# A change to a kernel

A Trainium2 kernel in Tile. Each change is traced through the code before it is run; then its result is given, and at the end why.

## The inputs

From the reference program:

~~~python
D_MODEL = 2048
BATCH = 1
SEQ = 256
DEPTH = 1
CHUNK = 64
D_MIX = D_MODEL
CONV_WIDTH = D_MIX // 2
CONV_GROUPS = 8
CONV_KERNEL = 31
DN_HEADS = 8
DN_HEAD_DIM = (D_MIX - CONV_WIDTH) // DN_HEADS
DN_WIDTH = DN_HEADS * DN_HEAD_DIM
SHORT_CONV = 4
D_FF = ((8 * D_MODEL // 3 + 255) // 256) * 256
N_MOD = 9
EPS = 1e-6
IN_SPLITS = [CONV_WIDTH, CONV_WIDTH, DN_WIDTH, DN_WIDTH, DN_WIDTH, DN_WIDTH, DN_HEADS, DN_HEADS]
IN_COLS = sum(IN_SPLITS)
kernel_name = "hybrid_conv_gdn_macaron_adaln"
_first_inputs = setup_inputs
_narrow_inputs = setup_inputs
~~~

The reference program's inputs, by name, type and shape:

~~~text
x: float32 [1, 256, 2048]
c: float32 [1, 2048]
w_ada: float32 [1, 2048, 18432]
b_ada: float32 [1, 18432]
ffn1_norm: float32 [1, 2048]
ffn1_wg: float32 [1, 2048, 5632]
ffn1_wu: float32 [1, 2048, 5632]
ffn1_wd: float32 [1, 5632, 2048]
mix_norm: float32 [1, 2048]
w_in: float32 [1, 2048, 6160]
w_dw: float32 [1, 31, 1024]
b_dw: float32 [1, 1024]
conv_ln_w: float32 [1, 1024]
conv_ln_b: float32 [1, 1024]
w_short: float32 [1, 4, 3072]
a_log: float32 [1, 8]
dt_bias: float32 [1, 8]
dn_norm_w: float32 [1, 128]
w_out: float32 [1, 2048, 2048]
ffn2_norm: float32 [1, 2048]
ffn2_wg: float32 [1, 2048, 5632]
ffn2_wu: float32 [1, 2048, 5632]
ffn2_wd: float32 [1, 5632, 2048]
final_norm: float32 [2048]
~~~

## The kernel

This version passes the check below.

~~~python
from contextlib import ExitStack, contextmanager
import numpy as np
import concourse.bass as bass
import concourse.tile as tile
from concourse import mybir
F32 = mybir.dt.float32
F32R = mybir.dt.float32r
I32 = mybir.dt.int32
AF = mybir.ActivationFunctionType
ALU = mybir.AluOpType
AX = mybir.AxisListType
P = 128
T = 256
D = 2048
KT = D // P
FF = 5632
FT = FF // P
FH = FT // 2
NH = 8
TAPS = 31
EPS = 1e-6
PARAMS = [
    ("b_ada", 144), ("n1", 16), ("n2", 16), ("n3", 16), ("nf", 16), ("w_dw", 8 * TAPS), ("b_dw", 8),
    ("ln_w", 8), ("ln_b", 8), ("w_short", 96), ("dn_norm", 1), ("a_log", 8), ("dt_bias", 8),
]
CONSTS = [("ident", P), ("upper", P), ("low", P)]
def spans(items):
    at, out = 0, {}
    for name, n in items:
        out[name] = slice(at, at + n)
        at += n
    return out, at
PSPAN, NPRM = spans(PARAMS)
CSPAN, NCST = spans(CONSTS)
class Body:
    def __init__(self, ctx, tc, x, c, prm, cst, e0, w_ada, wa1, gu1, wd1, w_in, w_ba, w_out, gu2, wd2, out):
        nc = tc.nc
        self.nc, self.tc = nc, tc
        self.x_d, self.c_d, self.prm_d, self.cst_d, self.e0_d, self.ada_d = x, c, prm, cst, e0, w_ada
        self.wa1_d, self.w_in_d, self.w_ba_d, self.w_out_d, self.out_d = wa1, w_in, w_ba, w_out, out
        self.gu_d, self.wd_d = (gu1, gu2), (wd1, wd2)
        self.bg, self.credit = [], 0.0
        self.n = 0
        pool = lambda name, bufs, **kw: ctx.enter_context(tc.tile_pool(name=name, bufs=bufs, **kw))
        self.pers = pool("pers", 1)
        self.rawp = pool("rawp", 4)
        self.hip = pool("hip", 3)
        self.lop = pool("lop", 3)
        self.hp = pool("hp", 16)
        self.tmp = pool("tmp", 2)
        self.small = pool("small", 2)
        self.mm = pool("mm", 5, space=bass.MemoryType.PSUM)
        self.aux = pool("aux", 3, space=bass.MemoryType.PSUM)
        self.dram = pool("scr", 1, space=bass.MemoryType.DRAM)
    def nm(self, s):
        self.n += 1
        return f"{s}{self.n}"
    def bank(self, pool=None):
        pool = pool or self.mm
        return pool.tile([P, 512], F32, tag="b", name=self.nm("ps"))
    def tile(self, pool, shape, tag, dtype=F32, **kw):
        return pool.tile(shape, dtype, tag=tag, name=self.nm(tag), **kw)
    def tick(self):
        self.credit += self.rate
        while self.bg and self.credit >= 1.0:
            self.credit -= 1.0
            if next(self.bg[0], None) is None:
                self.bg.pop(0)
    def drain(self):
        while self.bg:
            for _ in self.bg.pop(0):
                pass
    def spread(self, steps, off, step):
        tc = self.tc
        at = tc.cur_priority
        tc.cur_priority = at + off
        for _ in steps:
            tc.cur_priority += step
        end = tc.cur_priority
        tc.cur_priority = at
        return end - at
    def split(self, raw, shape):
        nc = self.nc
        hi = self.tile(self.hip, shape, "hi", F32R)
        nc.scalar.activation(out=hi, in_=raw, func=AF.Copy)
        lo = self.tile(self.lop, shape, "lo", F32R)
        nc.vector.tensor_tensor(out=lo, in0=raw, in1=hi.bitcast(F32), op=ALU.subtract)
        return hi, lo
    def weights(self, src):
        raw = self.tile(self.rawp, [P, 16, P], "raw")
        self.nc.sync.dma_start(out=raw, in_=src)
        for half in range(2):
            yield self.split(raw[:, half * 8:half * 8 + 8, :], [P, 8, P])
            self.tick()
    def mm3(self, out, whi, wlo, rhs, start, stop):
        nc = self.nc
        rhi, rlo = rhs
        nc.tensor.matmul(out, lhsT=whi, rhs=rhi, start=start, stop=False)
        nc.tensor.matmul(out, lhsT=whi, rhs=rlo, start=False, stop=False)
        nc.tensor.matmul(out, lhsT=wlo, rhs=rhi, start=False, stop=stop)
    def rsqrt(self, v, n, tag):
        nc = self.nc
        y = self.tile(self.small, [P, n], tag + "y")
        t = self.tile(self.small, [P, n], tag + "t")
        nc.vector.tensor_scalar(out=t.bitcast(I32), in0=v.bitcast(I32), scalar1=1, scalar2=None,
                                op0=ALU.logical_shift_right)
        nc.vector.tensor_scalar(out=y.bitcast(I32), in0=t.bitcast(I32), scalar1=-1.0, scalar2=1597463007.0,
                                op0=ALU.mult, op1=ALU.add)
        for _ in range(3):
            nc.vector.scalar_tensor_tensor(out=t, in0=y, scalar=-0.5, in1=y, op0=ALU.mult, op1=ALU.mult)
            nc.vector.tensor_tensor(out=t, in0=t, in1=v, op=ALU.mult)
            nc.vector.scalar_tensor_tensor(out=y, in0=t, scalar=1.5, in1=y, op0=ALU.add, op1=ALU.mult)
        return y
    def sq_acc(self, acc, src, first):
        nc = self.nc
        if first:
            nc.scalar.activation(out=acc, in_=src, func=AF.Square)
            return
        sq = self.tile(self.tmp, [P, T], "ht", bufs=3)
        nc.scalar.activation(out=sq, in_=src, func=AF.Square)
        nc.vector.tensor_tensor(out=acc, in0=acc, in1=sq, op=ALU.add)
    def token_rsqrt(self, acc, col):
        nc = self.nc
        ps = self.bank(self.aux)
        for s in range(2):
            nc.tensor.matmul(ps[:, s:s + 1], lhsT=acc[:, s * P:(s + 1) * P], rhs=col, start=True, stop=True)
        v = self.tile(self.small, [P, 2], "nv")
        nc.vector.tensor_scalar(out=v, in0=ps[:, 0:2], scalar1=EPS, scalar2=None, op0=ALU.add)
        r = self.rsqrt(v, 2, "n")
        dg = self.tile(self.tmp, [P, 2, P], "dg", bufs=1)
        for s in range(2):
            nc.vector.tensor_scalar(out=dg[:, s, :], in0=self.ident, scalar1=r[:, s:s + 1], scalar2=None, op0=ALU.mult)
        pb = self.bank(self.aux)
        nc.tensor.matmul(pb[:, 0:T], lhsT=self.ones, rhs=dg, start=True, stop=True)
        rb = self.tile(self.tmp, [P, T], "rb")
        nc.scalar.activation(out=rb, in_=pb[:, 0:T], func=AF.Copy)
        return rb
    def cond(self, pool):
        self.cb = self.tile(pool, [P, D], "cb")
        self.nc.sync.dma_start(out=self.cb, in_=self.c_d.broadcast_to([P, D]))
        self.nc.scalar.activation(out=self.cb, in_=self.cb, func=AF.Silu)
    def ada(self, n):
        nc = self.nc
        w = self.tile(self.rawp, [P, 16, P], "raw").rearrange("p a b -> p (a b)")
        nc.sync.dma_start(out=w, in_=self.ada_d[n])
        nc.vector.tensor_tensor_reduce(out=w, in0=w, in1=self.cb, scale=1.0, scalar=0.0, op0=ALU.mult, op1=ALU.add,
                                       accum_out=self.macc[:, n:n + 1])
    def ada_done(self, which, lo=0, hi=16, norm=None):
        nc = self.nc
        a, b = which * 16 + lo, which * 16 + hi
        m = self.mods[:, a:b]
        nc.vector.tensor_tensor(out=m, in0=self.macc[:, a:b], in1=self.prm[:, a:b], op=ALU.add)
        if norm is not None:
            nc.vector.scalar_tensor_tensor(out=m, in0=m, scalar=1.0, in1=norm[:, lo:hi], op0=ALU.add, op1=ALU.mult)
        elif which in (2, 8):
            nc.vector.tensor_scalar(out=m, in0=m, scalar1=0.5, scalar2=None, op0=ALU.mult)
    def ada_task(self, which, norm=None):
        for k in range(16):
            self.ada(which * 16 + k)
            if k < 15:
                yield 1
        self.ada_done(which, norm=norm)
        yield 1
    def h_make(self, k, rb, scale, shift):
        nc = self.nc
        sh = self.mods[:, shift * 16 + k:shift * 16 + k + 1]
        t = self.tile(self.tmp, [P, T], "ht", bufs=3)
        nc.vector.scalar_tensor_tensor(out=t, in0=self.x[:, k, :], scalar=self.mods[:, scale * 16 + k:scale * 16 + k + 1],
                                       in1=rb, op0=ALU.mult, op1=ALU.mult)
        h = self.tile(self.hp, [P, 2, T], "h", F32R)
        nc.scalar.activation(out=h[:, 0, :], in_=t, func=AF.Identity, bias=sh)
        nc.vector.scalar_tensor_tensor(out=h[:, 1, :], in0=t, scalar=sh, in1=h[:, 0, :].bitcast(F32),
                                       op0=ALU.add, op1=ALU.subtract)
        self.h[k] = h
    def rhs(self, t):
        return t[:, 0, :], t[:, 1, :]
    def put_split(self, dst, src):
        nc = self.nc
        nc.scalar.activation(out=dst[:, 0, :], in_=src, func=AF.Copy)
        nc.vector.tensor_tensor(out=dst[:, 1, :], in0=src, in1=dst[:, 0, :].bitcast(F32), op=ALU.subtract)
    def ffn_evac(self, ps):
        nc = self.nc
        g = self.tile(self.tmp, [P, T], "fg")
        nc.scalar.activation(out=g, in_=ps[:, 0, :], func=AF.Silu)
        nc.vector.tensor_tensor(out=g, in0=g, in1=ps[:, 1, :], op=ALU.mult)
        a = self.tile(self.actp, [P, 2, T], "act", F32R)
        self.put_split(a, g)
        return a
    def residual(self, m, ps, gate, sq=None):
        nc = self.nc
        xm = self.x[:, m, :]
        nc.vector.scalar_tensor_tensor(out=xm, in0=ps, scalar=self.mods[:, gate * 16 + m:gate * 16 + m + 1], in1=xm,
                                       op0=ALU.mult, op1=ALU.add)
        if sq is not None:
            self.sq_acc(sq, xm, m == 0)
    def ffn(self, which, gate, done, sq):
        gu, wd = self.gu_d[which], self.wd_d[which]
        for half in range(2):
            acts = list(done) if half == 0 else []
            for f in range(half * FH + len(acts), (half + 1) * FH):
                ps = self.bank().rearrange("p (g t) -> p g t", g=2)
                self.pair(ps, gu[f, 0], gu[f, 1], f == 0)
                acts.append(self.ffn_evac(ps))
            n = 0
            for ch in range(FH):
                for hi, lo in self.weights(wd[half, ch]):
                    for k in range(8):
                        m, j = divmod(n, FH)
                        if j == 0:
                            ps = self.bank()
                        self.mm3(ps[:, 0:T], hi[:, k, :], lo[:, k, :], self.rhs(acts[j]), j == 0, j == FH - 1)
                        if j == FH - 1:
                            self.residual(m, ps[:, 0:T], gate, sq if half else None)
                        n += 1
    def col_tile(self, ps, src):
        kk = 0
        for hi, lo in self.weights(src):
            for k in range(8):
                self.mm3(ps, hi[:, k, :], lo[:, k, :], self.rhs(self.h[kk]), kk == 0, kk == 15)
                kk += 1
    def pair(self, ps, a, b, together):
        if not together:
            self.col_tile(ps[:, 0, :], a)
            self.col_tile(ps[:, 1, :], b)
            return
        kk = 0
        for wa, wb in zip(self.weights(a), self.weights(b)):
            for k in range(8):
                for g, (hi, lo) in enumerate((wa, wb)):
                    self.mm3(ps[:, g, :], hi[:, k, :], lo[:, k, :], self.rhs(self.h[kk]), kk == 0 and g == 0, kk == 15 and g == 1)
                kk += 1
    def start(self):
        nc, pers = self.nc, self.pers
        self.prm = pers.tile([P, NPRM], F32, name="prm")
        nc.sync.dma_start(out=self.prm, in_=self.prm_d)
        self.cond(self.cbp)
        cst = pers.tile([P, NCST], F32, name="cst")
        nc.sync.dma_start(out=cst, in_=self.cst_d)
        self.ident, self.upper, self.low = (cst[:, CSPAN[n]] for n in ("ident", "upper", "low"))
        self.x = pers.tile([P, KT, T], F32, name="x")
        for q in range(4):
            nc.sync.dma_start(out=self.x[:, 4 * q:4 * q + 4, :], in_=self.x_d[:, 4 * q:4 * q + 4, :])
        self.ones = pers.tile([P, P], F32, name="ones")
        nc.gpsimd.memset(self.ones, 1.0)
        self.col = pers.tile([P, 1], F32, name="col")
        nc.gpsimd.memset(self.col, 1.0 / D)
        self.col2 = pers.tile([P, 1], F32, name="col2")
        nc.gpsimd.memset(self.col2, 2.0 / D)
        self.mods = pers.tile([P, 144], F32, name="mods")
        self.macc = pers.tile([P, 144], F32, name="macc")
        self.norms = {n: self.prm[:, PSPAN[n]] for n in ("n1", "n2", "n3", "nf")}
        self.h = [None] * KT
    def norm_acc(self):
        return self.tile(self.tmp, [P, T], "acc")
    def first(self):
        acc = self.norm_acc()
        for k in range(KT):
            self.sq_acc(acc, self.x[:, k, :], k == 0)
        rb = self.token_rsqrt(acc, self.col)
        banks = [self.bank() for _ in range(5)] + [None] * 3
        for k in range(KT):
            self.ada(16 + k)
            self.ada_done(1, k, k + 1, self.norms["n1"])
            self.ada(k)
            self.ada_done(0, k, k + 1)
            self.h_make(k, rb, 1, 0)
            if k == 0:
                for j in range(5, 8):
                    banks[j] = self.bank(self.aux)
            for jh, (hi, lo) in enumerate(self.weights(self.wa1_d[k])):
                for j in range(4):
                    ps = banks[jh * 4 + j].rearrange("p (g t) -> p g t", g=2)
                    for g in range(2):
                        w = j * 2 + g
                        self.mm3(ps[:, g, :], hi[:, w, :], lo[:, w, :], self.rhs(self.h[k]), k == 0 and g == 0, k == 15 and g == 1)
        return [self.ffn_evac(b.rearrange("p (g t) -> p g t", g=2)) for b in banks]
    def norm_h(self, acc, scale, shift):
        rb = self.token_rsqrt(acc, self.col)
        for k in range(KT):
            self.h_make(k, rb, scale, shift)
    def gates(self):
        nc, mx = self.nc, self.mx
        raw = self.tile(self.rawp, [P, 16, P], "raw").rearrange("p a b -> p (a b)")[:, 0:256].rearrange("p (k c) -> p k c", c=16)
        nc.sync.dma_start(out=raw, in_=self.w_ba_d)
        hi, lo = self.split(raw, [P, 16, 16])
        ps = self.bank(self.aux)
        for k in range(KT):
            self.mm3(ps[0:16, 0:T], hi[:, k, :], lo[:, k, :], self.rhs(self.h[k]), k == 0, k == 15)
        ba = self.tile(self.tmp, [P, T], "ht", bufs=3)
        nc.scalar.activation(out=ba[0:16, :], in_=ps[0:16, 0:T], func=AF.Copy)
        pt = self.bank(self.aux)
        for s in range(2):
            nc.tensor.transpose(out=pt[:, s * 16:(s + 1) * 16], in_=ba[0:16, s * P:(s + 1) * P],
                                identity=self.ident[0:16, 0:16])
        tok = self.tile(mx, [P, 2, 16], "tok")
        nc.vector.tensor_copy(out=tok, in_=pt[:, 0:32].rearrange("p (s c) -> p s c", s=2))
        S = lambda tag: self.tile(mx, [P, 2, 8], tag)
        xa, ex, en, de, sv, s2, po, g = (S(t) for t in ("xa", "ex", "en", "de", "sv", "s2", "po", "g"))
        dt = self.prm[:, PSPAN["dt_bias"]]
        for s in range(2):
            nc.vector.tensor_tensor(out=xa[:, s, :], in0=tok[:, s, 8:16], in1=dt, op=ALU.add)
        nc.scalar.activation(out=ex, in_=xa, func=AF.Abs)
        nc.scalar.activation(out=ex, in_=ex, func=AF.Exp, scale=-1.0)
        nc.vector.tensor_scalar(out=de, in0=ex, scalar1=2.0, scalar2=None, op0=ALU.add)
        nc.vector.reciprocal(out=de, in_=de)
        nc.vector.tensor_tensor(out=sv, in0=ex, in1=de, op=ALU.mult)
        nc.vector.tensor_tensor(out=s2, in0=sv, in1=sv, op=ALU.mult)
        nc.vector.tensor_scalar(out=po, in0=s2, scalar1=1.0 / 15, scalar2=1.0 / 13, op0=ALU.mult, op1=ALU.add)
        for d in (11, 9, 7, 5, 3, 1):
            nc.vector.tensor_tensor(out=po, in0=po, in1=s2, op=ALU.mult)
            nc.vector.tensor_scalar(out=po, in0=po, scalar1=1.0 / d, scalar2=None, op0=ALU.add)
        nc.vector.scalar_tensor_tensor(out=po, in0=sv, scalar=2.0, in1=po, op0=ALU.mult, op1=ALU.mult)
        nc.vector.scalar_tensor_tensor(out=po, in0=xa, scalar=0.0, in1=po, op0=ALU.max, op1=ALU.add)
        al = self.tile(mx, [P, 8], "al")
        nc.scalar.activation(out=al, in_=self.prm[:, PSPAN["a_log"]], func=AF.Exp)
        for s in range(2):
            nc.vector.scalar_tensor_tensor(out=g[:, s, :], in0=po[:, s, :], scalar=-1.0, in1=al, op0=ALU.mult, op1=ALU.mult)
        pc = self.bank(self.aux)
        g2 = g.rearrange("p s h -> p (s h)")
        nc.tensor.matmul(pc[:, 0:16], lhsT=self.upper, rhs=g2, start=True, stop=True)
        nc.tensor.matmul(pc[:, 16:32], lhsT=self.low, rhs=g2, start=True, stop=True)
        self.eG = self.tile(mx, [P, 16], "eG")
        nc.scalar.activation(out=self.eG, in_=pc[:, 0:16], func=AF.Exp)
        self.eR = self.tile(mx, [P, 16], "eR")
        nc.scalar.activation(out=self.eR, in_=pc[:, 16:32], func=AF.Exp)
        self.Lt, self.At, self.g2 = [], [], g2
        for b in range(4):
            gs = self.tile(self.dnt, [P, 4, P], "dt")
            for i in range(4):
                nc.gpsimd.tensor_scalar(out=gs[:, i, :], in0=self.low, scalar1=g2[:, b * 4 + i:b * 4 + i + 1], scalar2=None,
                                        op0=ALU.mult)
            pl = self.bank(self.aux)
            nc.tensor.matmul(pl, lhsT=self.upper, rhs=gs, start=True, stop=True)
            lt = self.tile(self.dnL, [P, 4, P], "L")
            nc.scalar.activation(out=lt, in_=pl.rearrange("p (u s) -> p u s", u=4), func=AF.Exp)
            nc.gpsimd.affine_select(out=lt, in_=lt, pattern=[[0, 4], [-1, P]], compare_op=ALU.is_gt, fill=0.0, base=0,
                                    channel_multiplier=1)
            self.Lt.append(lt)
        self.beta = self.tile(mx, [P, 16], "beta")
        nc.scalar.activation(out=self.beta.rearrange("p (s h) -> p s h", s=2), in_=tok[:, :, 0:8], func=AF.Sigmoid)
    def conv_in(self, j):
        nc = self.nc
        ps = self.bank().rearrange("p (g t) -> p g t", g=2)
        self.pair(ps, self.w_in_d[j], self.w_in_d[8 + j], j == 0)
        sg = self.tile(self.tmp, [P, T], "fg")
        nc.scalar.activation(out=sg, in_=ps[:, 1, :], func=AF.Sigmoid)
        xs = self.tile(self.kqp, [P, T], "kq")
        nc.vector.tensor_tensor(out=xs, in0=ps[:, 0, :], in1=sg, op=ALU.mult)
        off = max(60, self.conv_at - self.tc.cur_priority)
        self.conv_at = self.tc.cur_priority + self.spread(self.conv_taps(j, xs), off, 6)
    def conv_taps(self, j, xs):
        nc = self.nc
        acc = self.tile(self.cva, [P, T], "cva")
        w = lambda i: self.prm[:, PSPAN["w_dw"]][:, j * TAPS + i:j * TAPS + i + 1]
        nc.scalar.activation(out=acc, in_=xs, func=AF.Identity, scale=w(TAPS - 1), bias=self.prm[:, PSPAN["b_dw"]][:, j:j + 1])
        for i in range(1, TAPS):
            nc.vector.scalar_tensor_tensor(out=acc[:, i:T], in0=xs[:, 0:T - i], scalar=w(TAPS - 1 - i), in1=acc[:, i:T],
                                           op0=ALU.mult, op1=ALU.add)
            yield 0.33
        if j == 0:
            self.cacc = self.tile(self.mx, [P, T], "cacc")
            nc.gpsimd.tensor_copy(out=self.cacc, in_=acc)
        else:
            nc.gpsimd.tensor_tensor(out=self.cacc, in0=self.cacc, in1=acc, op=ALU.add)
        self.cv.append(acc)
    def conv_norm(self):
        nc = self.nc
        om = self.tile(self.mx, [P, P], "om")
        nc.gpsimd.memset(om, 2.0 / D)
        pm = self.bank(self.aux)
        nc.tensor.matmul(pm[:, 0:T], lhsT=om, rhs=self.cacc, start=True, stop=True)
        mu = self.tile(self.tmp, [P, T], "rb")
        nc.scalar.activation(out=mu, in_=pm[:, 0:T], func=AF.Copy)
        acc = self.norm_acc()
        for j in range(8):
            nc.vector.tensor_tensor(out=self.cv[j], in0=self.cv[j], in1=mu, op=ALU.subtract)
            self.sq_acc(acc, self.cv[j], j == 0)
            yield 0.7
        rb = self.token_rsqrt(acc, self.col2)
        yield 3.0
        for j in range(8):
            t = self.cv[j]
            nc.vector.tensor_tensor(out=t, in0=t, in1=rb, op=ALU.mult)
            nc.scalar.activation(out=t, in_=t, func=AF.Silu, scale=self.prm[:, PSPAN["ln_w"]][:, j:j + 1],
                                 bias=self.prm[:, PSPAN["ln_b"]][:, j:j + 1])
            y = self.tile(self.yp, [P, 2, T], "y", F32R)
            self.put_split(y, t)
            self.y[j] = y
            yield 0.8
    def short(self, ct, dst):
        nc = self.nc
        ps = self.bank()[:, 0:T]
        self.col_tile(ps, self.w_in_d[ct])
        w = lambda i: self.prm[:, PSPAN["w_short"]][:, (ct - 16) * 4 + i:(ct - 16) * 4 + i + 1]
        t = self.tile(self.tmp, [P, T], "fg")
        nc.scalar.activation(out=t, in_=ps, func=AF.Copy, scale=w(3))
        for i in range(1, 4):
            nc.vector.scalar_tensor_tensor(out=t[:, i:T], in0=ps[:, 0:T - i], scalar=w(3 - i), in1=t[:, i:T],
                                           op0=ALU.mult, op1=ALU.add)
        nc.scalar.activation(out=dst, in_=t, func=AF.Silu)
    def sumsq(self, ps4, out):
        nc = self.nc
        for i in range(4):
            j = self.tile(self.tmp, [P, P], "jk")
            nc.scalar.activation(out=j, in_=ps4[:, i * P:(i + 1) * P], func=AF.Square, accum_out=out[:, i:i + 1])
    def l2(self, v, n):
        nc = self.nc
        nc.vector.tensor_scalar(out=v, in0=v, scalar1=EPS, scalar2=None, op0=ALU.add)
        r = self.tile(self.mx, [P, n], self.nm("l2"))
        nc.vector.tensor_copy(out=r, in_=self.rsqrt(v, n, "d"))
        return r
    def dn_keys(self):
        nc, mx = self.nc, self.mx
        kn = self.tile(mx, [P, 16], "kn")
        self.kd = self.tile(self.dnk, [P, 8, P], "kd")
        for b in range(4):
            s, h0 = b // 2, (b % 2) * 4
            ps = self.bank(self.aux)
            for i in range(4):
                nc.tensor.transpose(out=ps[:, i * P:(i + 1) * P], in_=self.kT[h0 + i][:, s * P:(s + 1) * P], identity=self.ident)
            self.sumsq(ps, kn[:, b * 4:b * 4 + 4])
            if s == 0:
                for i in range(4):
                    nc.scalar.activation(out=self.kd[:, h0 + i, :], in_=ps[:, i * P:(i + 1) * P], func=AF.Copy,
                                         scale=self.eR[:, h0 + i:h0 + i + 1])
            yield 0.5
        rk = self.l2(kn, 16)
        self.brk = self.tile(mx, [P, 16], "brk")
        nc.vector.tensor_tensor(out=self.brk, in0=self.beta, in1=rk, op=ALU.mult)
        bk2 = self.tile(mx, [P, 16], "bk2")
        nc.vector.tensor_tensor(out=bk2, in0=self.brk, in1=rk, op=ALU.mult)
        self.nbk = self.tile(mx, [P, 16], "nbk")
        nc.vector.scalar_tensor_tensor(out=self.nbk, in0=bk2, scalar=-1.0, in1=self.eG, op0=ALU.mult, op1=ALU.mult)
        yield 2.0
        scr = self.dram.tile([4, 4, 4, 32, 32], F32, name="scr_l")
        scr2 = self.dram.tile([16, 4, 2, 16, 32], F32, name="scr_d")
        for b in range(4):
            s, h0 = b // 2, (b % 2) * 4
            ps = self.bank(self.aux)
            for i in range(4):
                kt = self.kT[h0 + i][:, s * P:(s + 1) * P]
                nc.tensor.matmul(ps[:, i * P:(i + 1) * P], lhsT=kt, rhs=kt, start=True, stop=True)
            lt = self.Lt[b]
            for i in range(4):
                u = b * 4 + i
                nc.vector.scalar_tensor_tensor(out=lt[:, i, :], in0=ps[:, i * P:(i + 1) * P], scalar=bk2[:, u:u + 1],
                                               in1=lt[:, i, :], op0=ALU.mult, op1=ALU.mult)
            for q in range(4):
                r = slice(q * 32, q * 32 + 32)
                nc.gpsimd.dma_start(out=scr[b].rearrange("u q r c -> q r u c")[q], in_=lt[r, :, r])
            yield 1.2
        ls = self.tile(self.dns, [P, 32, 32], "ls")
        for m in range(2):
            nc.gpsimd.dma_start(out=ls[m * 64:m * 64 + 64], in_=scr.rearrange("b u q r c -> (b u q) r c"))
        for b in range(4):
            for q in range(4):
                r = slice(q * 32, q * 32 + 32)
                nc.gpsimd.memset(self.Lt[b][r, :, r], 0.0)
        X = self.tile(self.dns, [P, 16, 32], "X")
        nc.gpsimd.dma_start(out=X, in_=self.e0_d)
        dit = self.dit
        nc.vector.memset(ls.rearrange("p r c -> p (r c)")[:, 0:1024:33], -1.0)
        for i in range(1, 32):
            pr = self.tile(self.dns, [P, 16, 32], "pr", bufs=1)
            nc.vector.tensor_tensor(out=pr[:, :, 0:i + 1], in0=X[:, :, 0:i + 1],
                                    in1=ls[:, i:i + 1, 0:i + 1].broadcast_to([P, 16, i + 1]), op=ALU.mult)
            nc.vector.tensor_reduce(out=X[:, :, i:i + 1], in_=pr[:, :, 0:i + 1], axis=AX.X, op=ALU.add, negate=True)
            yield 0.4 + 0.025 * i
        for m in range(2):
            nc.gpsimd.dma_start(out=scr2.rearrange("u q m a c -> m (u q) a c")[m], in_=X[m * 64:m * 64 + 64])
        for b in range(4):
            for q in range(4):
                r = slice(q * 32, q * 32 + 32)
                nc.gpsimd.dma_start(out=dit[b][r, :, r],
                                    in_=scr2[b * 4:b * 4 + 4].rearrange("u q m a c -> q (m a) u c")[q])
    def dn_inverse(self):
        nc, dit = self.nc, self.dit
        self.TT = []
        for b in range(4):
            four = lambda f: [f(i) for i in range(4)]
            cp = lambda dst, src: nc.scalar.activation(out=dst, in_=src.rearrange("p (u s) -> p u s", u=4), func=AF.Copy)
            v3 = lambda ps: ps.rearrange("p (u s) -> p u s", u=4)
            sl = lambda i: slice(i * P, (i + 1) * P)
            ps = self.bank(self.aux)
            four(lambda i: nc.tensor.transpose(out=ps[:, sl(i)], in_=dit[b][:, i, :], identity=self.ident))
            di = self.tile(self.dnt, [P, 4, P], "dt")
            cp(di, ps)
            ps = self.bank(self.aux)
            four(lambda i: nc.tensor.matmul(ps[:, sl(i)], lhsT=self.Lt[b][:, i, :], rhs=dit[b][:, i, :], start=True, stop=True))
            mt = self.tile(self.dnt, [P, 4, P], "dt")
            cp(mt, ps)
            yield 0.3
            t = di
            for _ in range(2):
                ps = self.bank(self.aux)
                four(lambda i: nc.tensor.matmul(ps[:, sl(i)], lhsT=mt[:, i, :], rhs=t[:, i, :], start=True, stop=True))
                t = self.tile(self.dnt, [P, 4, P], "dt")
                nc.vector.tensor_tensor(out=t, in0=di, in1=v3(ps), op=ALU.subtract)
                yield 0.7
            ps = self.bank(self.aux)
            four(lambda i: nc.tensor.matmul(ps[:, sl(i)], lhsT=t[:, i, :], rhs=mt[:, i, :], start=True, stop=True))
            tt = self.tile(self.dnL, [P, 4, P], "L")
            nc.vector.tensor_tensor(out=tt, in0=dit[b], in1=v3(ps), op=ALU.subtract)
            self.TT.append(tt)
            yield 0.7
    def dn_queries(self):
        nc, mx = self.nc, self.mx
        qn = self.tile(mx, [P, 16], "qn")
        for b in range(4):
            s, h0 = b // 2, (b % 2) * 4
            ps = self.bank(self.aux)
            for i in range(4):
                nc.tensor.transpose(out=ps[:, i * P:(i + 1) * P], in_=self.qT[h0 + i][:, s * P:(s + 1) * P], identity=self.ident)
            self.sumsq(ps, qn[:, b * 4:b * 4 + 4])
            ps = self.bank(self.aux)
            for i in range(4):
                r = slice(s * P, (s + 1) * P)
                nc.tensor.matmul(ps[:, i * P:(i + 1) * P], lhsT=self.kT[h0 + i][:, r], rhs=self.qT[h0 + i][:, r],
                                 start=True, stop=True)
            pu = self.bank(self.aux)
            for i in range(4):
                gs = self.tile(self.tmp, [P, P], "jk")
                nc.gpsimd.tensor_scalar(out=gs, in0=self.low, scalar1=self.g2[:, b * 4 + i:b * 4 + i + 1], scalar2=None,
                                        op0=ALU.mult)
                nc.tensor.matmul(pu[:, i * P:(i + 1) * P], lhsT=gs, rhs=self.upper, start=True, stop=True)
            at = self.tile(self.dnA, [P, 4, P], "A")
            nc.scalar.activation(out=at, in_=pu.rearrange("p (u s) -> p u s", u=4), func=AF.Exp)
            nc.gpsimd.affine_select(out=at, in_=at, pattern=[[0, 4], [1, P]], compare_op=ALU.is_ge, fill=0.0, base=0,
                                    channel_multiplier=-1)
            self.At.append(at)
            nc.vector.tensor_tensor(out=at, in0=at, in1=ps.rearrange("p (u s) -> p u s", u=4), op=ALU.mult)
            yield 0.7
        rq = self.l2(qn, 16)
        self.rq = self.tile(mx, [P, 16], "rqs")
        nc.vector.tensor_scalar(out=self.rq, in0=rq, scalar1=float(P) ** -0.5, scalar2=None, op0=ALU.mult)
        self.rq2 = self.tile(mx, [P, 16], "rq2")
        nc.vector.scalar_tensor_tensor(out=self.rq2, in0=self.rq, scalar=1.0 / P, in1=self.rq, op0=ALU.mult, op1=ALU.mult)
        yield 2.0
    def dn_values(self, h, vT):
        nc = self.nc
        ps = self.bank(self.aux)
        for s in range(2):
            nc.tensor.transpose(out=ps[:, s * P:(s + 1) * P], in_=vT[:, s * P:(s + 1) * P], identity=self.ident)
        for s in range(2):
            u = s * 8 + h
            nc.scalar.activation(out=self.R[u // 4][:, u % 4, :], in_=ps[:, s * P:(s + 1) * P], func=AF.Copy,
                                 scale=self.brk[:, u:u + 1])
    def dn_out(self):
        nc, mx = self.nc, self.mx
        sl = lambda i: slice(i * P, (i + 1) * P)
        v3 = lambda ps: ps.rearrange("p (u s) -> p u s", u=4)
        V, S = [None] * 4, [None] * 2
        for b in range(2):
            ps = self.bank(self.aux)
            for i in range(4):
                nc.tensor.matmul(ps[:, sl(i)], lhsT=self.TT[b][:, i, :], rhs=self.R[b][:, i, :], start=True, stop=True)
            V[b] = self.tile(self.dnt, [P, 4, P], "dt")
            nc.scalar.activation(out=V[b], in_=v3(ps), func=AF.Copy)
            ps = self.bank(self.aux)
            for i in range(4):
                nc.tensor.matmul(ps[:, sl(i)], lhsT=self.kd[:, b * 4 + i, :], rhs=V[b][:, i, :], start=True, stop=True)
            S[b] = self.tile(self.dnt, [P, 4, P], "dt")
            nc.scalar.activation(out=S[b], in_=v3(ps), func=AF.Copy)
            yield 0.3
            ps = self.bank(self.aux)
            for i in range(4):
                nc.tensor.matmul(ps[:, sl(i)], lhsT=self.kT[b * 4 + i][:, P:T], rhs=S[b][:, i, :], start=True, stop=True)
            R2 = self.R[b + 2]
            for i in range(4):
                u = 8 + b * 4 + i
                nc.vector.scalar_tensor_tensor(out=R2[:, i, :], in0=ps[:, sl(i)], scalar=self.nbk[:, u:u + 1],
                                               in1=R2[:, i, :], op0=ALU.mult, op1=ALU.add)
            yield 1.0
            ps = self.bank(self.aux)
            for i in range(4):
                nc.tensor.matmul(ps[:, sl(i)], lhsT=self.TT[b + 2][:, i, :], rhs=R2[:, i, :], start=True, stop=True)
            V[b + 2] = self.tile(self.dnt, [P, 4, P], "dt")
            nc.scalar.activation(out=V[b + 2], in_=v3(ps), func=AF.Copy)
            on = self.tile(self.small, [P, 8], "on")
            O = []
            for s in range(2):
                ub = b + 2 * s
                if s:
                    pq = self.bank(self.aux)
                    for i in range(4):
                        nc.tensor.matmul(pq[:, sl(i)], lhsT=self.qT[b * 4 + i][:, P:T], rhs=S[b][:, i, :], start=True, stop=True)
                ps = self.bank(self.aux)
                for i in range(4):
                    nc.tensor.matmul(ps[:, sl(i)], lhsT=self.At[ub][:, i, :], rhs=V[ub][:, i, :], start=True, stop=True)
                o = self.At[ub]
                if s:
                    for i in range(4):
                        u = ub * 4 + i
                        nc.scalar.activation(out=o[:, i, :], in_=pq[:, sl(i)], func=AF.Copy, scale=self.eG[:, u:u + 1])
                    nc.vector.tensor_tensor(out=o, in0=o, in1=v3(ps), op=ALU.add)
                else:
                    nc.scalar.activation(out=o, in_=v3(ps), func=AF.Copy)
                for i in range(4):
                    j = self.tile(self.tmp, [P, P], "jk")
                    nc.scalar.activation(out=j, in_=o[:, i, :], func=AF.Square, accum_out=on[:, s * 4 + i:s * 4 + i + 1])
                O.append(o)
                yield 0.5
            sc = self.tile(self.small, [P, 8], "osc")
            for s in range(2):
                u0 = (b + 2 * s) * 4
                nc.vector.tensor_tensor(out=sc[:, s * 4:s * 4 + 4], in0=on[:, s * 4:s * 4 + 4], in1=self.rq2[:, u0:u0 + 4], op=ALU.mult)
            nc.vector.tensor_scalar(out=sc, in0=sc, scalar1=EPS, scalar2=None, op0=ALU.add)
            r = self.rsqrt(sc, 8, "o")
            for s in range(2):
                u0 = (b + 2 * s) * 4
                nc.vector.tensor_tensor(out=r[:, s * 4:s * 4 + 4], in0=r[:, s * 4:s * 4 + 4], in1=self.rq[:, u0:u0 + 4], op=ALU.mult)
                for i in range(4):
                    nc.scalar.activation(out=O[s][:, i, :], in_=O[s][:, i, :], func=AF.Copy, scale=r[:, s * 4 + i:s * 4 + i + 1])
            yield 2.0
            for hp in range(2):
                ps = self.bank(self.aux)
                for i in range(2):
                    for s in range(2):
                        nc.tensor.transpose(out=ps[:, i * T + s * P:i * T + (s + 1) * P], in_=O[s][:, hp * 2 + i, :], identity=self.ident)
                for i in range(2):
                    h = b * 4 + hp * 2 + i
                    y = self.tile(self.hp, [P, 2, T], "h", F32R)
                    z = self.zs[h]
                    nc.vector.scalar_tensor_tensor(out=z, in0=ps[:, i * T:(i + 1) * T], scalar=self.prm[:, PSPAN["dn_norm"]], in1=z,
                                                   op0=ALU.mult, op1=ALU.mult)
                    self.put_split(y, z)
                    self.y[8 + h] = y
                yield 1.5
    def mix(self, sq):
        nc, tc = self.nc, self.tc
        with ExitStack() as ctx:
            pool = lambda name, bufs, **kw: ctx.enter_context(tc.tile_pool(name=name, bufs=bufs, **kw))
            self.mx = pool("mx", 1)
            self.yp = pool("yp", 8)
            self.cva = pool("cva", 8)
            self.kqp = pool("kqp", 16)
            self.dnL = pool("dnL", 4)
            self.dnt = pool("dnt", 5)
            self.cv, self.y, self.conv_at = [], [None] * 16, 0
            with tc.tile_pool(name="cbp2", bufs=1) as cbp:
                self.cond(cbp)
                self.bg, self.rate = [self.ada_task(7, self.norms["n3"])], 0.5
                self.gates()
                for j in range(8):
                    self.conv_in(j)
                self.drain()
            self.dnA = pool("dnA", 4)
            self.dnk = pool("dnk", 1)
            with tc.tile_pool(name="dns", bufs=1) as self.dns:
                self.dit = []
                for b in range(4):
                    t = self.tile(self.dnA, [P, 4, P], "A")
                    nc.gpsimd.memset(t, 0.0)
                    self.dit.append(t)
                self.kT, self.qT = [], []
                for h in range(8):
                    t = self.tile(self.kqp, [P, T], "kq")
                    self.short(24 + h, t)
                    self.kT.append(t)
                self.spread(self.dn_keys(), 0, 8)
                for h in range(8):
                    t = self.tile(self.kqp, [P, T], "kq")
                    self.short(16 + h, t)
                    self.qT.append(t)
            self.dnR = pool("dnR", 4)
            self.R = [self.tile(self.dnR, [P, 4, P], "R") for _ in range(4)]
            for h in range(8):
                t = self.tile(self.tmp, [P, T], "vt")
                self.short(32 + h, t)
                self.dn_values(h, t)
            self.spread(self.dn_inverse(), 0, 12)
            self.spread(self.dn_queries(), 60, 12)
            self.spread(self.conv_norm(), 120, 12)
            self.zs = []
            for h in range(8):
                ps = self.bank()[:, 0:T]
                self.col_tile(ps, self.w_in_d[40 + h])
                z = self.tile(self.cva, [P, T], "cva")
                nc.scalar.activation(out=z, in_=ps, func=AF.Silu)
                self.zs.append(z)
            self.spread(self.dn_out(), 0, 20)
            for half in range(2):
                for mp in range(KT // 2):
                    for i, (hi, lo) in enumerate(self.weights(self.w_out_d[half, mp])):
                        m = mp * 2 + i
                        ps = self.bank()[:, 0:T]
                        for k in range(8):
                            self.mm3(ps, hi[:, k, :], lo[:, k, :], self.rhs(self.y[half * 8 + k]), k == 0, k == 7)
                        self.residual(m, ps, 5, sq if half else None)
    def all(self):
        nc, tc = self.nc, self.tc
        self.rate = 0.0
        with tc.tile_pool(name="actp", bufs=FH) as self.actp, tc.tile_pool(name="cbp", bufs=1) as self.cbp:
            self.start()
            n = self.norms
            done = self.first()
            self.bg = [self.ada_task(2), self.ada_task(4, n["n2"]), self.ada_task(3), self.ada_task(5), self.ada_task(6)]
            acc = self.norm_acc()
            self.rate = 0.35
            self.ffn(0, 2, done, acc)
            self.drain()
        self.norm_h(acc, 4, 3)
        acc = self.norm_acc()
        self.mix(acc)
        with tc.tile_pool(name="actp2", bufs=FH) as self.actp, tc.tile_pool(name="cbp3", bufs=1) as cbp:
            self.norm_h(acc, 7, 6)
            acc = self.norm_acc()
            self.rate = 0.08
            self.bg = [self.late(cbp)]
            self.ffn(1, 8, [], acc)
            rb = self.token_rsqrt(acc, self.col)
            for k in range(KT):
                nc.vector.scalar_tensor_tensor(out=self.x[:, k, :], in0=self.x[:, k, :], scalar=n["nf"][:, k:k + 1], in1=rb,
                                               op0=ALU.mult, op1=ALU.mult)
                if k % 4 == 3:
                    nc.sync.dma_start(out=self.out_d[:, k - 3:k + 1, :], in_=self.x[:, k - 3:k + 1, :])
    def late(self, pool):
        self.cond(pool)
        yield 1
        yield from self.ada_task(8)
def layout(a):
    f = np.ascontiguousarray
    cols = lambda v: v.reshape(-1, P).T
    prm = [
        cols(a["b_ada"][0]), cols(a["ffn1_norm"][0]), cols(a["mix_norm"][0]), cols(a["ffn2_norm"][0]), cols(a["final_norm"]),
        a["w_dw"][0].reshape(TAPS, 8, P).transpose(2, 1, 0).reshape(P, 8 * TAPS), cols(a["b_dw"][0]),
        cols(a["conv_ln_w"][0]), cols(a["conv_ln_b"][0]),
        a["w_short"][0].reshape(4, 24, P).transpose(2, 1, 0).reshape(P, 96), cols(a["dn_norm_w"][0]),
        np.broadcast_to(a["a_log"][0], (P, 8)), np.broadcast_to(a["dt_bias"][0], (P, 8)),
    ]
    i = np.arange(P)
    cst = np.concatenate([np.eye(P), i[:, None] <= i[None, :], i[:, None] > i[None, :]], axis=1).astype(np.float32)
    e0 = np.zeros((2, 64, 16, 32), np.float32)
    for m in range(32):
        e0[m // 16, :, m % 16, m] = 1.0
    tiles = lambda w: w.reshape(w.shape[0] // P, P, w.shape[1] // P, P)
    out = {
        "x": f(a["x"][0].T.reshape(KT, P, T).transpose(1, 0, 2)), "c": f(a["c"]), "prm": f(np.concatenate(prm, axis=1)),
        "cst": f(cst), "e0": e0.reshape(P, 16, 32), "w_ada": f(a["w_ada"][0].T.reshape(144, P, D)),
    }
    wg, wu = tiles(a["ffn1_wg"][0]), tiles(a["ffn1_wu"][0])
    both = np.stack([wg[:, :, 0:8], wu[:, :, 0:8]], axis=3)
    out["wa1"] = f(both.reshape(KT, P, 16, P))
    for n in "12":
        g, u = tiles(a[f"ffn{n}_wg"][0]), tiles(a[f"ffn{n}_wu"][0])
        out["gu" + n] = f(np.stack([g, u]).transpose(3, 0, 2, 1, 4))
        d = tiles(a[f"ffn{n}_wd"][0])
        d = d.reshape(2, FH, P, KT, P).transpose(0, 3, 1, 2, 4).reshape(2, FH, 16, P, P)
        out["wd" + n] = f(d.transpose(0, 1, 3, 2, 4))
    w = a["w_in"][0]
    out["w_in"] = f(tiles(w[:, :6144]).transpose(2, 1, 0, 3))
    out["w_ba"] = f(w[:, 6144:].reshape(KT, P, 16).transpose(1, 0, 2))
    d = tiles(a["w_out"][0]).reshape(2, 8, P, 8, 2, P).transpose(0, 3, 2, 4, 1, 5)
    out["w_out"] = f(d.reshape(2, 8, P, 16, P))
    return out
NAMES = ["x", "c", "prm", "cst", "e0", "w_ada", "wa1", "gu1", "wd1", "w_in", "w_ba", "w_out", "gu2", "wd2"]
def kernel(**inputs):
    import concourse.bacc as bacc
    from concourse.bass_utils import run_bass_kernel_spmd
    arrays = layout({k: np.asarray(v) for k, v in inputs.items()})
    nc = bacc.Bacc("TRN2", target_bir_lowering=False, num_devices=1)
    args = [nc.dram_tensor("in_" + n, arrays[n].shape, F32, kind="ExternalInput").ap() for n in NAMES]
    args.append(nc.dram_tensor("out", (P, KT, T), F32, kind="ExternalOutput").ap())
    with tile.TileContext(nc) as tc, ExitStack() as ctx:
        Body(ctx, tc, *args).all()
    r = run_bass_kernel_spmd(nc, [{"in_" + n: arrays[n] for n in NAMES}], core_ids=[0])
    o = np.asarray(r.results[0]["out"])
    return o.transpose(2, 1, 0).reshape(1, T, D)
~~~

## The check

Each version is built for the chip and then run in the instruction-level simulator with its race detector on. The run must end, and the outputs must be finite and agree with the reference within bounds. A version can fail by a data race, a semaphore race, a deadlock, NaN or inf, wrong values, a read of memory that it has not written, or a refusal by the build. The simulator fills memory that was never written with NaN and refuses most reads of bytes that still belong to an earlier tile. Tile gives a tile its slot at its first write; tiles of one tag take their slots in the order in which the code first writes them, while other ready work may be reordered; a deadlock over slots is found when the kernel is built.

## Change 1, to the kernel above

~~~diff
--- before.py
+++ after.py
@@ -61,7 +61,7 @@
     def tile(self, pool, shape, tag, dtype=F32, **kw):
         return pool.tile(shape, dtype, tag=tag, name=self.nm(tag), **kw)
     def tick(self):
-        self.credit += self.rate
+        self.credit = self.credit + self.rate if self.bg else 0.0
         while self.bg and self.credit >= 1.0:
             self.credit -= 1.0
             if next(self.bg[0], None) is None:
@@ -141,7 +141,7 @@
         self.nc.scalar.activation(out=self.cb, in_=self.cb, func=AF.Silu)
     def ada(self, n):
         nc = self.nc
-        w = self.tile(self.rawp, [P, 16, P], "raw").rearrange("p a b -> p (a b)")
+        w = self.tile(self.adap, [P, 16, P], "raw").rearrange("p a b -> p (a b)")
         nc.sync.dma_start(out=w, in_=self.ada_d[n])
         nc.vector.tensor_tensor_reduce(out=w, in0=w, in1=self.cb, scale=1.0, scalar=0.0, op0=ALU.mult, op1=ALU.add,
                                        accum_out=self.macc[:, n:n + 1])
@@ -639,6 +639,7 @@
             self.cv, self.y, self.conv_at = [], [None] * 16, 0
             with tc.tile_pool(name="cbp2", bufs=1) as cbp:
                 self.cond(cbp)
+                self.adap = self.rawp
                 self.bg, self.rate = [self.ada_task(7, self.norms["n3"])], 0.5
                 self.gates()
                 for j in range(8):
@@ -690,7 +691,8 @@
     def all(self):
         nc, tc = self.nc, self.tc
         self.rate = 0.0
-        with tc.tile_pool(name="actp", bufs=FH) as self.actp, tc.tile_pool(name="cbp", bufs=1) as self.cbp:
+        with tc.tile_pool(name="actp", bufs=FH) as self.actp, tc.tile_pool(name="cbp", bufs=1) as self.cbp, \
+                tc.tile_pool(name="adap", bufs=2) as self.adap:
             self.start()
             n = self.norms
             done = self.first()
@@ -702,10 +704,11 @@
         self.norm_h(acc, 4, 3)
         acc = self.norm_acc()
         self.mix(acc)
-        with tc.tile_pool(name="actp2", bufs=FH) as self.actp, tc.tile_pool(name="cbp3", bufs=1) as cbp:
+        with tc.tile_pool(name="actp2", bufs=FH) as self.actp, tc.tile_pool(name="cbp3", bufs=1) as cbp, \
+                tc.tile_pool(name="adap2", bufs=2) as self.adap:
             self.norm_h(acc, 7, 6)
             acc = self.norm_acc()
-            self.rate = 0.08
+            self.rate = 0.25
             self.bg = [self.late(cbp)]
             self.ffn(1, 8, [], acc)
             rb = self.token_rsqrt(acc, self.col)
~~~

### Trace

1. The hunks, in order.
 - `tick`: `credit` becomes 0.0 on any tick where `self.bg` is empty; otherwise it adds `rate` as before.
 - `ada`: the 8192-byte adaLN row tile comes from `self.adap`, tag "raw", instead of `self.rawp`. Shape, dtype and view are unchanged.
 - `mix`: `self.adap = self.rawp` before the `ada_task(7)` generator is made.
 - First `with` in `all`: new pool "adap", 2 slots, bound to `self.adap`.
 - Second `with`: new pool "adap2", 2 slots; `rate` in the last FFN goes from 0.08 to 0.25.

2. Name lifetime: is `self.adap` always an open pool when `ada` runs? `first()` calls `ada` inside the first `with`. The five tasks of the first FFN run in `ffn(0, ...)` or in `self.drain()`, which is indented inside that `with`. Generators read `self.adap` on each step, and none survives the drain. `norm_h(acc, 4, 3)` makes no `ada` call. In `mix`, the assignment to `rawp` precedes the first tick, and `self.drain()` stands inside `cbp2`. The second `with` rebinds `self.adap` to "adap2" before `self.late` is listed. Every call finds an open pool.

3. Space in the first phase, bytes per partition.
 - `pers`: `prm` has 593 columns, 2372; `cst` 1536; `x` 16384; `ones` 512; `mods` and `macc` 576 each; `col`, `col2` small. About 22.0 K in all (21964).
 - `rawp` 4 x 8192 = 32768; `hip` and `lop` 3 x 4096 each = 24576; `hp` 16 x 2048 = 32768.
 - `tmp`: ht 3072, dg 1024, rb, fg, acc and vt 2048 each, jk 1024 = 13312. `small` is about 700.
 - Running sum about 126.1 K bytes. `actp` 22 x 2048 = 45056 and `cbp` 8192 give about 179340; the new 16384 gives about 195700.
 The Trainium skill's SBUF page puts usable space at about 208 KiB, 212992 bytes, so about 17 K stays free. The `mix` phase, without the new pools, gets larger: pools of about 62.4 K plus `dnA`, `dnk`, `dns` 20.5 K reach about 209 K, and that is unchanged by the diff. The second `with` repeats the 195.7 K sum. Space holds.

4. `tick` in the first phase. In `first()` the list is empty, so credit is 0.0; formerly rate 0.0 gave the same. In `ffn(0, 2, ...)`, `done` holds 8, so half 0 runs f = 8..21: 14 pairs x 4 ticks = 56. The gate read is `self.mods[:, gate * 16 + m...]` with gate 2. Task 2 calls `ada_done` on its 16th step, which needs 16 credits: tick 46 at 0.35. 46 is below 56, so the writer is traced before the first `residual`. The whole FFN has 56 + 88 + 88 = 232 ticks, about 81 credits, against 85 steps (five tasks x 16 yields plus one exhaustion each). The list never empties there, so the reset never fires, and `drain` finishes modulations 4, 3, 5, 6. Identical to before.

5. `tick` in `mix`: rate 0.5 over 8 `conv_in` calls, four ticks each except the first. In `pair` with `together`, `zip` stops when the first generator ends, so the second generator's last tick is missed: 3 ticks for j = 0, 31 in all. About 15 steps run, and `drain` finishes task 7, whose `ada_done` carries `n3`. Modulation 5 came from the earlier drain, before the `w_out` residuals.

6. The important consequence: after that drain, the ticks of `short`, the z tiles and `w_out` used to pile up credit with an empty list: 16 + 16 + 16 + 16 + 32 = 96 ticks x 0.5 = 48 credits. At the first tick of `ffn(1, ...)` that credit ran the whole of `late` at once. Now those ticks set credit to 0.0. Is modulation 8 then written too late for `residual(m, ps, 8)`, leaving `mods[:, 128:144]` unwritten when read?
 `late` takes one step for `self.cond(pool)`, then 16 steps of `ada_task(8)`, the last of which calls `ada_done(8)`. That is 17 credits; at 0.25 exactly, 68 ticks. Half 0 has `acts = []`, so 22 pairs: 3 ticks for f = 0 and 21 x 4 = 84, total 87, before any `wd` chunk. Tick 68 falls at f = 17 (3 + 16 x 4 = 67 ticks through f = 16). The write of `mods[:, 128:144]` precedes the first `residual` in program order. At the old 0.08, 87 ticks would give 6 steps, so the new rate matters, and it is sufficient. 0.25 is exact in binary, so no rounding loses a step.

7. First step of `late`: `self.cb` is rebuilt in `cbp3` before any `ada` of this phase reads `in1=self.cb`. The `cbp2` tile was last read by task 7, already drained. The DMA writes all of `cb`, then Silu covers it. Nothing unwritten is read.

8. Slots of "adap": can two buffers deadlock? Each tile has one DMA write, then one in-place `tensor_tensor_reduce` on the vector engine reading `w` and `cb`, then it is free. In `first`, k = 0 uses slot 0 for row 16 and slot 1 for row 0; k = 1 waits only for the k = 0 reductions, which depend on `cb` and their own DMA. Neither depends on weights, banks or `h`. Conversely, `rawp` now carries only weights in these phases; split halves release after the casts, whose `hi`/`lo` slots free as matmuls complete, and those need `h[k]`, which needs the reductions. The dependency goes one way, without a ring. In `mix`, the two share `rawp` exactly as in the order before.

9. Reuse and legality. The "adap" bytes are later taken by `mix` pools, and `mix` bytes by "adap2"; these are Tile pools, so release dependencies on the DMA and the reduction are tracked. The operands remain full 128-partition fp32 SBUF tiles, with the same sync-queue DMA and vector instruction. Each partition row of 2048 floats is contiguous, so the DMA shape does not change.

10. Weighing: the riskiest new access is `residual` reading modulation 8 after the lost credit; `self.rate = 0.25` closes it with 68 of 87 ticks used. The second is space, closed by about 17 K free. No fault was found in pool lifetimes or slot waits. The forecast is that the version passes with the same values.

Verdict before the run: it passes the check (chance of passing: 91 in 100).

### Result

The version passed the check.

## Why change 1 passed

A near version read memory that it had not written, or went out of bounds:

~~~text
RuntimeError: Attempt to read data for sbuf tensor mods_111 (id: 13) accessed memory that's uninitialized
~~~

From that version to this one:

~~~diff
--- before.py
+++ after.py
@@ -709,5 +709,5 @@
             self.norm_h(acc, 7, 6)
             acc = self.norm_acc()
-            self.rate = 0.08
+            self.rate = 0.25
             self.bg = [self.late(cbp)]
             self.ffn(1, 8, [], acc)
~~~

The riskiest point is `residual(m, ps, 8)`, which reads `mods` columns 128 to 143. Only `ada_done(8)` writes them, on the 17th step of `late` (one for `self.cond(pool)`, 16 for `ada_task(8)`).

The new `tick` zeroes `credit` while `self.bg` is empty. The 96 empty ticks in `mix` therefore no longer bank the 48 credits that formerly ran `late` at once.

Half 0 of `ffn(1, ...)` gives 3 + 21 x 4 = 87 ticks, and two more pass before the first residual, at `n` = 21 of the `wd` loop. `self.rate = 0.25` needs 68 ticks, so the write is traced first.

The near version differs only in `self.rate = 0.08`. Its 89 ticks give 7.12 credits, so 7 steps, and 17 steps need 213 ticks. The residual is traced before its writer, and Tile has no earlier write to make it wait for. The message names `mods_111` as uninitialized. The columns are not printed, but 128 upward is likely.

The rule comes from the code (writer traced before reader) and from the message.

On a chip. No chip run of this version is shown, and a pass in the simulator leaves that open.

The trace in hindsight. The forecast was right. Step 6 decided it: it found the lost 48 credits, counted 87 ticks, placed tick 68 at f = 17, and said the old 0.08 would be too slow, which the near run confirms. The recounts agree: 96 empty ticks, 232 ticks and 81 credits against 85 steps in the first FFN, 31 ticks in `conv_in`, and 195.7 K bytes in the first phase. Two remarks are false but harmless. Step 4 says `drain` finishes modulations 4, 3, 5, 6, and step 5 says modulation 5 came from that drain. By step 4's own count, tasks 2, 4, 3 and 5 take 4 x 17 = 68 of the 81 credits, so they end inside `ffn(0, ...)`, and `drain` runs only the last steps of task 6. The result settles the doubts over space, pool lifetimes and the two "adap" slots as far as the build and the simulator go. Step 8's claim that no slot ring exists was argued from dependencies, and the build agreed.

To carry over. When a change alters the pacing of background steps traced among other work, recount the ticks before the first reader of what they write, including any credit that was silently banked earlier and is now cleared.
